# A change to a kernel

A Trainium2 kernel in Tile. Each change is traced through the code before it is run; then its result is given, and at the end why.

## The inputs

From the reference program:

~~~python
D_MODEL = 2048
BATCH = 1
SEQ = 512
DEPTH = 1
CHUNK = 64
EPS = 1e-6
MIN_FORGET = 1e-30
A_VAL = 128
A_KEY = 128
A_VW = D_MODEL // 2
A_HEADS = A_VW // A_VAL
A_KW = A_HEADS * A_KEY
B_WIDTH = D_MODEL // 2
B_WINDOWS = (2, 4, 8, 16)
B_GROUPS = len(B_WINDOWS)
B_GW = B_WIDTH // B_GROUPS
IN_SIZES = (A_KW, A_KW, A_VW, A_VW, B_WIDTH, B_WIDTH, D_MODEL, D_MODEL)
IN_COLS = sum(IN_SIZES)
IN_SPLITS = [int(v) for v in np.cumsum(IN_SIZES)[:-1]]
kernel_name = "hybrid_hgrn2_pool_gated_trunk"
_drawn_inputs = setup_inputs
def setup_inputs(seed: int = 0) -> dict:
    key = jax.random.key(seed)
    ks = jax.random.split(key, 16)
    nrm = jax.random.normal
    f32 = jnp.float32
    return {
        "x": nrm(ks[0], (BATCH, SEQ, D_MODEL), f32),
        "c": nrm(ks[1], (BATCH, D_MODEL), f32),
        "w_ada": nrm(ks[2], (DEPTH, D_MODEL, 3 * D_MODEL), f32) * (0.5 * D_MODEL ** -0.5),
        "b_ada": nrm(ks[3], (DEPTH, 3 * D_MODEL), f32) * 0.02,
        "norm_pre": 1.0 + 0.1 * nrm(ks[4], (DEPTH, D_MODEL), f32),
        "norm_post": 1.0 + 0.1 * nrm(ks[5], (DEPTH, D_MODEL), f32),
        "w_in": nrm(ks[6], (DEPTH, D_MODEL, IN_COLS), f32) * D_MODEL ** -0.5,
        "lower_bounds": nrm(ks[7], (DEPTH, A_KW), f32),
        "hgrn_norm": 1.0 + 0.1 * nrm(ks[8], (DEPTH, A_VW), f32),
        "pool_w": nrm(ks[9], (DEPTH, B_GROUPS, B_GW, B_GW), f32) * B_GW ** -0.5,
        "pool_scale": 1.0 + 0.1 * nrm(ks[10], (DEPTH, B_WIDTH), f32),
        "w_proj_a": nrm(ks[11], (DEPTH, A_VW, D_MODEL), f32) * A_VW ** -0.5,
        "w_proj_b": nrm(ks[12], (DEPTH, B_WIDTH, D_MODEL), f32) * B_WIDTH ** -0.5,
        "w_out": nrm(ks[13], (DEPTH, D_MODEL, D_MODEL), f32) * D_MODEL ** -0.5,
    }
def setup_inputs(seed=0):
    import zlib
    import numpy as np
    out = dict(_drawn_inputs(seed))
    spreads = {}
    factors = {}
    for name, (base, spread) in spreads.items():
        noise = np.random.default_rng([zlib.crc32(name.encode()), seed]).standard_normal(out[name].shape)
        drawn = base * np.exp(spread * noise) if base else spread * noise
        out[name] = __import__('jax').numpy.asarray(drawn.astype(out[name].dtype))
    for name, factor in factors.items():
        out[name] = (out[name] * factor).astype(out[name].dtype)
    return out
~~~

## The kernel

This version passes the check below.

~~~python
from contextlib import ExitStack, nullcontext
from itertools import cycle
import concourse.bass as bass
import concourse.tile as tile
from concourse import mybir
from concourse.masks import make_identity
from concourse._compat import with_exitstack
F32 = mybir.dt.float32
F32R = mybir.dt.float32r
I32 = mybir.dt.int32
AF = mybir.ActivationFunctionType
ALU = mybir.AluOpType
P = 128
D = 2048
S = 512
KT = D // P
TT = S // P
NH = 8
EPS = 1e-6
MIN_FORGET = 1e-30
CH = 64
LN_SPLIT = 2.0**50
D0, D1, D2, D3, D4, D5, D6 = 20, 10, 12, 10, 6, 5, 6
WINDOWS = (2, 4, 8, 16)
OFF_Q, OFF_F, OFF_V, OFF_ZA = 0, 1024, 2048, 3072
OFF_VB, OFF_ZB, OFF_GA, OFF_GB = 4096, 5120, 6144, 8192
@with_exitstack
def trunk(ctx, tc, x, c, w_ada, b_ada, norm_pre, norm_post, w_in, lower_bounds, hgrn_norm,
          pool_w, pool_scale, w_proj_a, w_proj_b, w_out, out):
    nc = tc.nc
    x, w_ada, w_in, out = x[0], w_ada[0], w_in[0], out[0]
    pool_w, w_proj_a, w_proj_b, w_out = pool_w[0], w_proj_a[0], w_proj_b[0], w_out[0]
    const = ctx.enter_context(tc.tile_pool(name="const", bufs=1))
    act = ctx.enter_context(tc.tile_pool(name="act", bufs=1))
    ring = ctx.enter_context(tc.tile_pool(name="ring", bufs=1))
    small = ctx.enter_context(tc.tile_pool(name="small", bufs=2))
    dram = ctx.enter_context(tc.tile_pool(name="dram", bufs=1, space=bass.MemoryType.DRAM))
    ps = ctx.enter_context(tc.tile_pool(name="ps", bufs=4, space=bass.MemoryType.PSUM))
    pg = ctx.enter_context(tc.tile_pool(name="pg", bufs=4, space=bass.MemoryType.PSUM))
    def t_h(name, dt=F32R):
        return act.tile([P, S], dt, tag="h", bufs=32, name=name)
    def t_s(name, dt=F32):
        return act.tile([P, S], dt, tag="s", bufs=32, name=name)
    def t_w(name, n=S, dt=F32):
        return act.tile([P, 528], dt, tag="w", bufs=10, name=name)[:, :n]
    def t_ps(name):
        return ps.tile([P, S], F32, tag="ps", name=name)
    def t_pg(name):
        return pg.tile([P, S], F32, tag="pg", name=name)
    last_load = [None]
    def load(dst, src):
        if last_load[0] is None:
            d = nc.sync.dma_start(dst, src)
        else:
            with tc.issue_after(last_load[0]):
                d = nc.sync.dma_start(dst, src)
        last_load[0] = ins_of(d)
    last_hi, last_w = [None], [None]
    turn = cycle((0, 1))
    def ins_of(d):
        return getattr(d, "ins", d)
    in_order, last_mm = [False], [None]
    def matmul(o, lhsT, rhs, start, stop):
        if in_order[0] and last_mm[0] is not None:
            with tc.issue_after(last_mm[0]):
                d = nc.tensor.matmul(o, lhsT, rhs, start=start, stop=stop)
        else:
            d = nc.tensor.matmul(o, lhsT, rhs, start=start, stop=stop)
        last_mm[0] = ins_of(d)
    def transpose(o, src):
        with tc.issue_after(last_mm[0]):
            last_mm[0] = ins_of(nc.tensor.transpose(o, src, ident))
    steps, wait, heads_done = [], [0], []
    def tick(n=1):
        wait[0] -= n
        while steps and wait[0] <= 0:
            try:
                wait[0] += next(steps[0])
            except StopIteration:
                steps.pop(0)
        if not steps:
            wait[0] = 0
    def finish_heads(n):
        while steps and len(heads_done) < n:
            tick(1)
    ident = const.tile([P, P], F32, name="ident")
    make_identity(nc, ident)
    ones = const.tile([P, P], F32, name="ones")
    nc.vector.memset(ones, 1.0)
    ones_v = const.tile([P, P], F32R, name="ones_v")
    nc.vector.tensor_scalar(ones_v, ones, 1.0 / P, None, op0=ALU.mult)
    eps_t = const.tile([P, 1], F32, name="eps_t")
    nc.vector.memset(eps_t, EPS)
    scan_mask = const.tile([P, S], F32, name="scan_mask")
    nc.vector.memset(scan_mask, 1.0)
    nc.vector.memset(scan_mask.rearrange("p (c t) -> p c t", t=CH)[:, :, 0:1], 0.0)
    inv_pos = const.tile([P, 16], F32, name="inv_pos")
    for i in range(16):
        nc.gpsimd.memset(inv_pos[:, i:i + 1], 1.0 / (i + 1))
    def band_mask(name, step, lo, hi, m, nb):
        t = const.tile([P, nb * m], F32, name=name)
        nc.gpsimd.memset(t, 1.0)
        v = t.rearrange("p (b r) -> p b r", r=m)
        nc.gpsimd.affine_select(out=v, in_=v, compare_op=ALU.is_ge, fill=0.0, base=-lo,
                                pattern=[[-step, nb], [0, m]], channel_multiplier=1)
        nc.gpsimd.affine_select(out=v, in_=v, compare_op=ALU.is_ge, fill=0.0, base=hi,
                                pattern=[[step, nb], [0, m]], channel_multiplier=-1)
        return t
    masks = {m: [band_mask(f"mask_{m}_{i}", 4 * m, i * m, i * m + m - 1, (3 - i) * m, P // (4 * m)) for i in range(3)]
             for m in (2, 8)}
    mask_pair = const.tile([P, P], F32, name="mask_pair")
    for i in range(2):
        nc.gpsimd.tensor_copy(mask_pair.rearrange("p (b two) -> p b two", two=2)[:, :, i], band_mask(f"mask_pair_{i}", 2, 0, i, 1, CH))
    vec_in = const.tile([96, P], F32, name="vec_in")
    R_C, R_NP, R_SH, R_SC, R_LB, R_HN, R_PS, NR = 0, 16, 32, 48, 64, 72, 80, 88
    for r0, r1, src in (
        (R_C, R_NP, c), (R_NP, R_SH, norm_pre), (R_SH, R_LB, b_ada[:, 0:2 * D]),
        (R_LB, R_HN, lower_bounds), (R_HN, R_PS, hgrn_norm), (R_PS, NR, pool_scale),
    ):
        nc.scalar.dma_start(vec_in[r0:r1, :], src.rearrange("o (r p) -> (o r) p", p=P))
    def w_piece(name, src, k0, nk, c0, n, eng=None):
        raw = ring.tile([P, nk, n], F32, tag="raw", bufs=4, name=f"{name}_raw")
        load(raw, src[k0 * P:(k0 + nk) * P, c0:c0 + n].rearrange("(k p) n -> p k n", p=P))
        hi = ring.tile([P, nk, n], F32R, tag="whi", bufs=4, name=f"{name}_hi")
        lo = ring.tile([P, nk, n], F32R, tag="wlo", bufs=4, name=f"{name}_lo")
        last_w[0] = ins_of(nc.scalar.copy(hi, raw))
        (eng or (nc.gpsimd if steps and next(turn) else nc.vector)).tensor_sub(lo, raw, hi.bitcast(F32))
        return hi, lo
    def split(name, src, alloc, eng=None):
        hi, lo = alloc(f"{name}_hi", F32R), alloc(f"{name}_lo", F32R)
        last_hi[0] = ins_of(nc.scalar.copy(hi, src))
        (eng or nc.vector).tensor_sub(lo, src, hi.bitcast(F32))
        return hi, lo
    def mm3(o, wh, wl, xh, xl, first, last):
        matmul(o, wh, xh, first, False)
        matmul(o, wh, xl, False, False)
        matmul(o, wl, xh, False, last)
        if in_order[0]:
            tick()
    vp = t_pg("vec_ps")
    nc.tensor.transpose(vp[:, :NR], vec_in[:NR, :], ident[:NR, :NR])
    vec = const.tile([P, NR], F32, name="vec")
    nc.vector.tensor_copy(vec, vp[:, :NR])
    c_act = const.tile([P, KT], F32, name="c_act")
    nc.scalar.activation(c_act, vec[:, R_C:R_NP], AF.Silu)
    lb_raw = vec[:, R_LB:R_HN]
    lb = const.tile([P, NH], F32, name="lb")
    oml = const.tile([P, NH], F32, name="oml")
    lb_e = const.tile([P, NH], F32, name="lb_e")
    lb_r = const.tile([P, NH], F32, name="lb_r")
    lb_m = const.tile([P, NH], F32, name="lb_m")
    nc.vector.tensor_copy(lb_m, lb_raw)
    nc.vector.tensor_sub(lb_e, lb_raw, lb_m)
    nc.scalar.activation(lb_e, lb_e, AF.Exp)
    nc.vector.reciprocal(lb_r, lb_e)
    nc.vector.tensor_mul(lb_e, lb_e, lb_r)
    nc.vector.tensor_sub(lb, lb_e, lb_e)
    nc.vector.tensor_scalar(oml, lb, -1.0, 1.0, op0=ALU.mult, op1=ALU.add)
    ada_acc = {}
    def ada_sum(k, k0, n, src):
        if k < 2:
            ada_acc[k0, k] = t_w(f"ada_acc_{k0}_{k}", n)
        acc = ada_acc[k0, k % 2]
        if k < 2:
            nc.vector.tensor_scalar(acc, src, c_act[:, k:k + 1], None, op0=ALU.mult)
        else:
            nc.vector.scalar_tensor_tensor(acc, src, c_act[:, k:k + 1], acc, op0=ALU.mult, op1=ALU.add)
        if k == KT - 1:
            nc.vector.tensor_add(acc, acc, ada_acc[k0, 0])
            ada_acc[k0] = acc
    def ada(k0, nk, rows=range(KT)):
        n = 2 * nk * P
        for k in rows:
            a = (t_h(f"ada_{k0}_{k}", F32) if k0 < 4 else t_s(f"ada_{k0}_{k}"))[:, :n]
            load(a.rearrange("p (s n) -> p s n", s=2),
                 w_ada[k * P:(k + 1) * P, 0:2 * D].rearrange("p (s n) -> p s n", s=2)[:, :, k0 * P:(k0 + nk) * P])
            ada_sum(k, k0, n, a)
    for kr in range(0, KT, 4):
        a0 = ring.tile([P, 4, 2, P], F32, tag="raw", bufs=4, name=f"ada_0_{kr}")
        for i in range(2):
            load(a0[:, :, i], w_ada[kr * P:(kr + 4) * P, i * D:i * D + P].rearrange("(r p) n -> p r n", p=P))
        for r in range(4):
            ada_sum(kr + r, 0, 2 * P, a0[:, r].rearrange("p s n -> p (s n)"))
    xq = [[t_s(f"x_{t}_{j}") for j in range(4)] for t in range(TT)]
    for t in range(TT):
        for j in range(4):
            load(xq[t][j], x[t * P:(t + 1) * P, j * S:(j + 1) * S])
    def rstd_of(ssum, n, tag, r):
        v = small.tile([P, 1], F32, tag=f"{tag}_v", name=f"{tag}_v")
        r0 = small.tile([P, 1], F32, tag=f"{tag}_r", name=f"{tag}_r")
        y = small.tile([P, 1], F32, tag=f"{tag}_y", name=f"{tag}_y")
        nc.vector.tensor_scalar(v, ssum, 1.0 / n, EPS, op0=ALU.mult, op1=ALU.add)
        nc.scalar.activation(r0, v, AF.Sqrt)
        nc.vector.reciprocal(r0, r0)
        nc.vector.scalar_tensor_tensor(y, r0, r0, v, op0=ALU.mult, op1=ALU.mult)
        nc.vector.tensor_scalar(y, y, -0.5, 1.5, op0=ALU.mult, op1=ALU.add)
        nc.vector.tensor_mul(r, r0, y)
    g_base = const.tile([P, KT], F32, name="g_base")
    nc.vector.scalar_tensor_tensor(g_base, vec[:, R_SC:R_LB], 1.0, vec[:, R_NP:R_SH], op0=ALU.add, op1=ALU.mult)
    warm = small.tile([P, 1], F32, tag="warm", name="warm")
    nc.scalar.activation(warm, lb_e[:, 0:1], AF.Sqrt)
    ssx = const.tile([P, TT, 4], F32, name="ssx")
    rx = const.tile([P, TT], F32, name="rx")
    diag = [const.tile([P, P], F32, name=f"diag_{t}") for t in range(TT)]
    with tc.high_priority():
        for t in range(TT):
            for j in range(4):
                junk = t_w(f"junk_{t}_{j}")
                nc.scalar.activation(junk, xq[t][j], AF.Square, accum_out=ssx[:, t, j:j + 1])
            s1 = small.tile([P, 1], F32, tag="s1", name=f"ssx_{t}")
            nc.vector.reduce_sum(s1, ssx[:, t], axis=mybir.AxisListType.X)
            rstd_of(s1, D, "rx", rx[:, t:t + 1])
            rx_done = nc.vector.tensor_scalar(diag[t], ident, rx[:, t:t + 1], None, op0=ALU.mult)
    hh, hl = [None] * KT, [None] * KT
    def make_h(k0, nk):
        acc = ada_acc[k0]
        mp = t_pg(f"mod_ps_{k0}")
        for i in range(2 * nk):
            nc.tensor.matmul(mp[:, i:i + 1], acc[:, i * P:(i + 1) * P], ones[:, 0:1], start=True, stop=True)
        sh = const.tile([P, nk], F32, name=f"sh_{k0}")
        g = const.tile([P, nk], F32, name=f"g_{k0}")
        for r in range(nk):
            k = k0 + r
            nc.scalar.activation(g[:, r:r + 1], mp[:, nk + r:nk + r + 1], AF.Identity,
                                 scale=vec[:, R_NP + k:R_NP + k + 1], bias=g_base[:, k:k + 1])
            nc.scalar.activation(sh[:, r:r + 1], mp[:, r:r + 1], AF.Identity, bias=vec[:, R_SH + k:R_SH + k + 1])
        for r in range(nk):
            k = k0 + r
            tp = t_pg(f"xT_{k}")
            for t in range(TT):
                o, xs = tp[:, t * P:(t + 1) * P], xq[t][k // 4][:, (k % 4) * P:(k % 4 + 1) * P]
                if k < 4:
                    nc.tensor.matmul(o, xs, diag[t], start=True, stop=True)
                else:
                    nc.tensor.transpose(o, xs, ident)
            hf = t_w(f"hf_{k}")
            nc.scalar.activation(hf, tp, AF.Identity, scale=g[:, r:r + 1], bias=sh[:, r:r + 1])
            hh[k], hl[k] = split(f"h_{k}", hf, t_h, nc.gpsimd)
    def cols(name, src, k0, nk, c0, xh, xl, outs, k_first, k_last, eng=None):
        cols_mm(w_piece(name, src, k0, nk, c0, P * len(outs), eng), k0, nk, xh, xl, outs, k_first, k_last)
    def cols_mm(w, k0, nk, xh, xl, outs, k_first, k_last):
        wh, wl = w
        for m, o in enumerate(outs):
            for r in range(nk):
                k = k0 + r
                mm3(o, wh[:, r, m * P:(m + 1) * P], wl[:, r, m * P:(m + 1) * P],
                    xh[k], xl[k], k == k_first, k == k_last)
    def proj2(name, src, nk, c0, xh, xl, outs):
        for k0 in range(0, nk, 4):
            cols(f"{name}_{k0}", src, k0, 4, c0, xh, xl, outs, 0, nk - 1)
    def in2(name, c0):
        outs = [t_ps(f"{name}_ps0"), t_ps(f"{name}_ps1")]
        proj2(name, w_in, KT, c0, hh, hl, outs)
        return outs
    a_raw, q_t, v_t = [None] * NH, [None] * NH, [[None] * TT for _ in range(2)]
    def evac_f(h, p):
        a_raw[h] = t_s(f"a_{h}")
        nc.scalar.copy(a_raw[h], p)
    def evac_q(h, p):
        q_t[h] = t_s(f"q_{h}")
        nc.scalar.activation(q_t[h], p, AF.Silu)
    def v_half(i):
        outs = [t_ps(f"v_{i}_ps{t}") for t in range(TT)]
        for k0 in range(0, KT, 2):
            wh, wl = w_piece(f"v_{i}_{k0}", w_in, k0, 2, OFF_V + i * S, S)
            for r in range(2):
                k = k0 + r
                for t in range(TT):
                    sl = slice(t * P, (t + 1) * P)
                    matmul(outs[t], hh[k][:, sl], wh[:, r], k == 0, False)
                    matmul(outs[t], hh[k][:, sl], wl[:, r], False, False)
                    matmul(outs[t], hl[k][:, sl], wh[:, r], False, k == KT - 1)
                    tick()
        for t in range(TT):
            v_t[i][t] = t_s(f"v_{i}_{t}")
            if t % 2:
                nc.scalar.copy(v_t[i][t], outs[t])
            else:
                nc.vector.tensor_copy(v_t[i][t], outs[t])
    y_dram = [dram.tile([NH, P, S], F32, name="ya_dram"), dram.tile([NH, P, S], F32, name="yb_dram")]
    sz_a = [None] * NH
    o_sb = [None] * NH
    def hgrn(h):
        lb_h, oml_h = lb[:, h:h + 1], oml[:, h:h + 1]
        sg = t_w(f"sg_{h}")
        nc.scalar.activation(sg, a_raw[h], AF.Sigmoid)
        kk = t_w(f"k_{h}")
        nc.scalar.activation(kk, a_raw[h], AF.Sigmoid, scale=-1.0)
        nc.vector.tensor_scalar(kk, kk, oml_h, None, op0=ALU.mult)
        nc.vector.tensor_scalar(sg, sg, oml_h, lb_h, op0=ALU.mult, op1=ALU.add)
        nc.vector.tensor_scalar(sg, sg, MIN_FORGET, None, op0=ALU.max)
        l1 = t_w(f"l1_{h}")
        nc.vector.tensor_scalar(l1, sg, 1.0 / LN_SPLIT, None, op0=ALU.min)
        nc.vector.tensor_scalar(sg, sg, 1.0 / LN_SPLIT, None, op0=ALU.max)
        nc.scalar.activation(l1, l1, AF.Ln, scale=LN_SPLIT)
        nc.scalar.activation(sg, sg, AF.Ln)
        nc.vector.tensor_add(l1, l1, sg)
        v2 = lambda t: t.rearrange("p (b two) -> p b two", two=2)
        kp, qp = t_w(f"kp_{h}"), t_w(f"qp_{h}")
        nc.scalar.activation(v2(kp)[:, :, 0], v2(l1)[:, :, 1], AF.Exp, scale=0.5)
        nc.scalar.activation(v2(kp)[:, :, 1], v2(l1)[:, :, 1], AF.Exp, scale=-0.5)
        q = q_t[h]
        nc.vector.tensor_mul(v2(qp)[:, :, 0], v2(q)[:, :, 0], v2(kp)[:, :, 1])
        nc.vector.tensor_mul(v2(qp)[:, :, 1], v2(q)[:, :, 1], v2(kp)[:, :, 0])
        nc.vector.tensor_mul(kp, kk, kp)
        L = sg
        nc.vector.tensor_tensor_scan(L, scan_mask, l1, 0.0, op0=ALU.mult, op1=ALU.add)
        sd = t_w(f"sd_{h}")
        nc.gpsimd.memset(sd, 0.0)
        sc = sd.rearrange("p (c t) -> p c t", c=TT)
        def quarter_operands(m):
            nb = P // (4 * m)
            E = t_w(f"E_{h}_{m}")
            Er, Lr = (t.rearrange("p (b r) -> p b r", r=m) for t in (E, L))
            nc.vector.tensor_sub(Er, Lr[:, :, m - 1:m].to_broadcast([P, S // m, m]), Lr)
            nc.scalar.activation(E, E, AF.Exp)
            nc.vector.tensor_mul(E, kk, E)
            qs = []
            for half in range(2):
                qt = t_w(f"qs_{h}_{m}_{half}", 384)
                sl = slice(half * 256, half * 256 + 256)
                Lv, qv = (t[:, sl].rearrange("p (c b n) -> p c b n", c=2, n=4 * m) for t in (L, q))
                dst = [qt.rearrange("p (c t) -> p c t", c=2)[:, :, c0:c0 + w * 32].rearrange("p c (b n) -> p c b n", n=w * m)
                       for c0, w in ((0, 3), (96, 2), (160, 1))]
                for i in range(3):
                    nc.vector.tensor_sub(dst[i], Lv[:, :, :, (i + 1) * m:],
                                         Lv[:, :, :, (i + 1) * m - 1:(i + 1) * m].to_broadcast([P, 2, nb, (3 - i) * m]))
                nc.scalar.activation(qt, qt, AF.Exp)
                for i in range(3):
                    nc.vector.tensor_mul(dst[i], qv[:, :, :, (i + 1) * m:], dst[i])
                qs.append(qt)
            return E, qs
        def quarter_scores(m, E, qs):
            nb = P // (4 * m)
            for half in range(2):
                o = t_pg(f"lv_{h}_{m}_{half}")[:, :384].rearrange("p (c t) -> p c t", c=2)
                for c in range(2):
                    cc = 2 * half + c
                    matmul(o[:, c], E[:, cc * P:(cc + 1) * P], qs[half][:, c * 192:(c + 1) * 192], True, True)
                sv = sc[:, 2 * half:2 * half + 2].rearrange("p c (b n) -> p c b n", n=4 * m)
                for i, (c0, w) in enumerate(((0, 3), (96, 2), (160, 1))):
                    nc.vector.copy_predicated(
                        sv[:, :, :, (i + 1) * m:],
                        masks[m][i].rearrange("p (b n) -> p b n", n=w * m).bitcast(I32).unsqueeze(1).to_broadcast([P, 2, nb, w * m]),
                        o[:, :, c0:c0 + w * 32].rearrange("p c (b n) -> p c b n", n=w * m))
        E2 = quarter_operands(2)
        yield D0
        po = t_pg(f"po_{h}")
        for cc in range(TT):
            sl = slice(cc * P, (cc + 1) * P)
            matmul(po[:, sl], kp[:, sl], qp[:, sl], True, True)
        nc.vector.copy_predicated(sc, mask_pair.bitcast(I32).unsqueeze(1).to_broadcast([P, TT, P]),
                                  po.rearrange("p (c t) -> p c t", c=TT))
        E8 = quarter_operands(8)
        yield D1
        quarter_scores(2, *E2)
        m = 32
        Lv, qv, kv = (t.rearrange("p (b two r) -> p b two r", two=2, r=m) for t in (L, q, kk))
        ref = Lv[:, :, 0, m - 1:m].to_broadcast([P, 8, m])
        E = t_w(f"E_{h}_{m}")
        Ev = E.rearrange("p (two b r) -> p two b r", two=2, r=m)
        nc.vector.tensor_sub(Ev[:, 0], ref, Lv[:, :, 0, :])
        nc.vector.tensor_sub(Ev[:, 1], Lv[:, :, 1, :], ref)
        nc.scalar.activation(E, E, AF.Exp)
        nc.vector.tensor_mul(Ev[:, 0], kv[:, :, 0, :], Ev[:, 0])
        nc.vector.tensor_mul(Ev[:, 1], qv[:, :, 1, :], Ev[:, 1])
        Lc = L.rearrange("p (c t) -> p c t", t=CH)
        T = Lc[:, :, CH - 1]
        R = t_w(f"R_{h}")
        nc.vector.tensor_sub(R.rearrange("p (c t) -> p c t", t=CH), Lc[:, :, CH - 1:CH].to_broadcast([P, 8, CH]), Lc)
        nc.scalar.activation(R, R, AF.Exp)
        G = small.tile([P, 2, 8], F32, tag="G", name=f"G_{h}")
        nc.gpsimd.memset(G, 0.0)
        T4 = T.rearrange("p (a b) -> p a b", b=4)
        G4 = G[:, 0].rearrange("p (a b) -> p a b", b=4)
        nc.gpsimd.tensor_copy(G4[:, :, 0], T4[:, :, 1])
        nc.gpsimd.tensor_copy(G4[:, :, 3], T4[:, :, 2])
        nc.gpsimd.tensor_copy(G[:, 1, 2:3], T[:, 3:4])
        nc.gpsimd.tensor_add(G[:, 1, 1:2], G[:, 1, 2:3], T[:, 2:3])
        nc.gpsimd.tensor_add(G[:, 1, 0:1], G[:, 1, 1:2], T[:, 1:2])
        nc.gpsimd.tensor_copy(G[:, 1, 5:6], T[:, 4:5])
        nc.gpsimd.tensor_add(G[:, 1, 6:7], G[:, 1, 5:6], T[:, 5:6])
        nc.gpsimd.tensor_add(G[:, 1, 7:8], G[:, 1, 6:7], T[:, 6:7])
        nc.scalar.activation(G, G, AF.Exp)
        A = t_w(f"A_{h}")
        nc.scalar.activation(A, L, AF.Exp)
        nc.vector.tensor_mul(A, q, A)
        nc.vector.tensor_mul(R, kk, R)
        yield D2
        quarter_scores(8, *E8)
        def scaled(dst, src, c0, g):
            nc.vector.tensor_mul(dst.rearrange("p (c t) -> p c t", t=CH),
                                 src[:, c0 * CH:c0 * CH + dst.shape[1]].rearrange("p (c t) -> p c t", t=CH),
                                 G[:, g, c0:c0 + dst.shape[1] // CH].unsqueeze(2).to_broadcast([P, dst.shape[1] // CH, CH]))
        X, Y = t_w(f"X_{h}"), t_w(f"Y_{h}")
        scaled(Y[:, 0:256], R, 0, 1)
        scaled(Y[:, 256:512], A, 4, 1)
        scaled(X[:, 0:128], R, 0, 0)
        scaled(X[:, 128:256], A, 2, 0)
        scaled(X[:, 256:384], R, 4, 0)
        scaled(X[:, 384:512], A, 6, 0)
        yield D3
        pair = t_pg(f"lv_{h}_32").rearrange("p (e c t) -> p e c t", e=2, c=TT)
        for cc in range(TT):
            sl = slice(cc * CH, (cc + 1) * CH)
            matmul(pair[:CH, 0, cc], E[:, sl], E[:, 256 + cc * CH:256 + (cc + 1) * CH], True, True)
            matmul(pair[:CH, 1, cc], R[:, cc * P:cc * P + CH], A[:, cc * P + CH:(cc + 1) * P], True, True)
        sv = sd.rearrange("p (c b two r) -> p c b two r", c=TT, two=2, r=m)
        for b in range(2):
            nc.vector.tensor_copy(sv[b * CH:b * CH + m, :, b, 1, :], pair[b * m:(b + 1) * m, 0, :, b * m:(b + 1) * m])
        nc.vector.tensor_copy(sc[:CH, :, CH:], pair[:CH, 1])
        far = t_pg(f"far_{h}")
        matmul(far[:, 0:128], X[:, 0:128], X[:, 128:256], True, True)
        matmul(far[:, 128:256], X[:, 256:384], X[:, 384:512], True, True)
        for i in range(2):
            transpose(far[:, 256 + i * P:256 + (i + 1) * P], Y[:, i * P:(i + 1) * P])
        so = t_w(f"so_{h}")
        nc.scalar.copy(so, far)
        yield D4
        V = [v_t[h // 4][t][:, (h % 4) * P:(h % 4 + 1) * P] for t in range(TT)]
        sp = t_pg(f"state_{h}")[:, :P]
        for i in range(2):
            matmul(sp, so[:, 256 + i * P:256 + (i + 1) * P], V[i], i == 0, i == 1)
        st = t_w(f"state_{h}_sb", P)
        nc.scalar.copy(st, sp)
        yield D5
        op = t_pg(f"o_{h}")
        matmul(op[:, 0:128], V[0], sd[:, 0:128], True, False)
        matmul(op[:, 128:256], V[0], so[:, 0:128], False, False)
        matmul(op[:, 128:256], V[1], sd[:, 128:256], False, False)
        matmul(op[:, 256:384], V[2], sd[:, 256:384], False, False)
        matmul(op[:, 384:512], V[2], so[:, 128:256], False, False)
        matmul(op[:, 384:512], V[3], sd[:, 384:512], False, False)
        matmul(op[:, 256:512], st, Y[:, 256:512], False, True)
        o = t_s(f"o_{h}")
        nc.scalar.copy(o, op)
        sq = t_w(f"sq_{h}")
        nc.scalar.activation(sq, op, AF.Square)
        sqh, sql = split(f"sq_{h}", sq, lambda name, dt: t_w(name, S, dt))
        yield D6
        ms = t_pg(f"ms_{h}")
        matmul(ms, ones_v, sqh, True, False)
        matmul(ms, ones_v, sql, False, True)
        nc.scalar.activation(sq, ms, AF.Sqrt, bias=eps_t)
        nc.vector.reciprocal(sq, sq)
        nc.vector.tensor_mul(o, o, sq)
        o_sb[h] = o
        heads_done.append(h)
    def gate_a(h, p):
        sz = t_w(f"sza_{h}")
        nc.scalar.activation(sz, p, AF.Silu)
        sz_a[h] = sz
    def finish_a(h):
        y = o_sb[h]
        nc.vector.scalar_tensor_tensor(y, y, vec[:, R_HN + h:R_HN + h + 1], sz_a[h], op0=ALU.mult, op1=ALU.mult)
        nc.gpsimd.dma_start(y_dram[0][h], y)
    pooled = [None] * NH
    def pool_tile(i, p):
        w = WINDOWS[i // 2]
        v = t_w(f"vb_{i}", 528)
        nc.vector.memset(v[:, 0:16], 0.0)
        nc.scalar.copy(v[:, 16:528], p)
        cur, n, lo = v, 1, 0
        while n < w:
            nxt = t_w(f"vb_{i}_{n}", 528)
            lo += n
            nc.vector.tensor_add(nxt[:, lo:528], cur[:, lo:528], cur[:, lo - n:528 - n])
            cur, n = nxt, 2 * n
        if w > 1:
            nc.vector.scalar_tensor_tensor(cur[:, 16:16 + w - 1], cur[:, 16:16 + w - 1], float(w),
                                           inv_pos[:, 0:w - 1], op0=ALU.mult, op1=ALU.mult)
        pl = t_w(f"pl_{i}")
        nc.vector.scalar_tensor_tensor(pl, cur[:, 16:528], 1.0 / w, v[:, 16:528], op0=ALU.mult, op1=ALU.subtract)
        pooled[i] = split(f"pl_{i}", pl, t_s)
    def pool_group(gi, zp):
        hi, lo = w_piece(f"pw_{gi}", pool_w[gi], 0, 2, 0, 256)
        for m in range(2):
            i = 2 * gi + m
            sz = t_w(f"szb_{i}")
            nc.scalar.activation(sz, zp[m], AF.Silu)
            mx = t_pg(f"mix_{i}")
            for k in range(2):
                ph, pl = pooled[2 * gi + k]
                mm3(mx, hi[:, k, m * P:(m + 1) * P], lo[:, k, m * P:(m + 1) * P], ph, pl, k == 0, k == 1)
            y = t_w(f"yb_{i}")
            nc.vector.scalar_tensor_tensor(y, mx, vec[:, R_PS + i:R_PS + i + 1], sz, op0=ALU.mult, op1=ALU.mult)
            nc.gpsimd.dma_start(y_dram[1][i], y)
    gate = [None] * 4
    def gate_rows(j, k):
        if k == 0:
            gate[j] = t_w(f"gate_{j}")
        t = t_w(f"gw_{j}_{k}")
        load(t, w_ada[k * P:(k + 1) * P, 2 * D + j * S:2 * D + (j + 1) * S])
        if k == 0:
            nc.vector.tensor_scalar(gate[j], t, c_act[:, 0:1], None, op0=ALU.mult)
        else:
            nc.vector.scalar_tensor_tensor(gate[j], t, c_act[:, k:k + 1], gate[j], op0=ALU.mult, op1=ALU.add)
    def gate_finish(j):
        acc = gate[j]
        br = t_w(f"bg_{j}")
        load(br[0:1, :], b_ada[:, 2 * D + j * S:2 * D + (j + 1) * S])
        nc.vector.tensor_add(acc[0:1, :], acc[0:1, :], br[0:1, :])
        np_b = t_w(f"npost_{j}")
        load(np_b, norm_post[:, j * S:(j + 1) * S].to_broadcast([P, S]))
        gp = t_pg(f"gate_ps_{j}")
        matmul(gp, ones, acc, True, True)
        nc.vector.tensor_mul(acc, gp, np_b)
    A = [(OFF_F, 4), (OFF_Q, 2)]
    B = [(OFF_F + S, 4), (OFF_Q + 256, 2)]
    gp = nc.gpsimd
    def banks(name):
        return [t_ps(f"{name}_{i}") for i in range(4)], [t_pg(f"{name}_{i}") for i in range(4, 6)]
    saved = {"A": [None] * 6, "B": [None] * 6}
    def w_part(name, k0, k1):
        return [w_piece(f"{name}_{k0}_{i}", w_in, k0, k1 + 1 - k0, c0, n * P, gp)
                for i, (c0, n) in enumerate({"A": A, "B": B}[name])]
    def mm_part(name, w, banks_, k0, k1, k_first, k_last):
        for i in range(2):
            cols_mm(w[i], k0, k1 + 1 - k0, hh, hl, banks_[i], k_first, k_last)
    def spill(name, banks_):
        for i, p in enumerate(banks_[0] + banks_[1]):
            if saved[name][i] is None:
                saved[name][i] = t_s(f"saved_{name}_{i}")
                nc.scalar.copy(saved[name][i], p)
            else:
                nc.vector.tensor_add(saved[name][i], p, saved[name][i])
    def x_scale(j):
        for t in range(TT):
            nc.scalar.activation(xq[t][j], xq[t][j], AF.Copy, scale=rx[:, t:t + 1])
    runs = [("A", (0, 0), (1, 2)), ("B", (0, 0), (1, 2), (3, 4)), ("A", (3, 4), (5, 6)), ("B", (5, 6), (7, 8)),
            ("A", (7, 8), (9, 10)), ("B", (9, 10), (11, 12)), ("A", (11, 12), (13, 14), (15, 15)), ("B", (13, 14), (15, 15))]
    chunks = [(r[0], k0, k1, r[1][0], r[-1][1]) for r in runs for k0, k1 in r[1:]]
    H0, H1 = range(KT // 2), range(KT // 2, KT)
    ada_at = {0: [(1, range(KT))], 1: [(3, H0)], 2: [(3, H1)], 3: [(5, H0)], 4: [(5, H1)], 5: [(7, H0)], 6: [(7, H1)],
              7: [(9, H0)], 8: [(9, H1)], 9: [(11, H0)], 10: [(11, H1)], 11: [(13, H0)], 12: [(13, H1)], 13: [(15, range(KT))]}
    h_at = {0: 0, 1: 1, 3: 3, 5: 5, 7: 7, 9: 9, 11: 11, 13: 13, 14: 15}
    scale_at = {2: 1, 5: 2, 9: 3}
    w_next = w_part("A", 0, 0)
    for n, (name, k0, k1, k_first, k_last) in enumerate(chunks):
        w, w_ins = w_next, last_w[0]
        for k, rows in ada_at.get(n, ()):
            with tc.issue_after(ins_of(rx_done)):
                ada(k, 1 if k == 15 else 2, rows)
        if n + 1 < len(chunks):
            w_next = w_part(*chunks[n + 1][:3])
        if n in h_at:
            with tc.issue_after(w_ins) if n > 1 else nullcontext():
                make_h(h_at[n], 1 if h_at[n] in (0, 15) else 2)
        if n in scale_at:
            with tc.issue_after(last_hi[0]):
                x_scale(scale_at[n])
        if k0 == k_first:
            p = banks(f"g0_{n}")
        mm_part(name, w, p, k0, k1, k_first, k_last)
        if k1 == k_last:
            spill(name, p)
    for i in range(4):
        a_raw[i], a_raw[4 + i] = saved["A"][i], saved["B"][i]
    for i in range(2):
        for n, q in ((i, saved["A"][4 + i]), (2 + i, saved["B"][4 + i])):
            q_t[n] = q
            nc.scalar.activation(q, q, AF.Silu)
    in_order[0] = True
    v_half(0)
    steps += [hgrn(h) for h in range(4)]
    for h in (4, 6):
        o2 = in2(f"q{h}", OFF_Q + h * P)
        evac_q(h, o2[0]); evac_q(h + 1, o2[1])
    v_half(1)
    steps += [hgrn(h) for h in range(4, NH)]
    for gi in range(4):
        o2 = in2(f"vb{gi}", OFF_VB + gi * 256)
        pool_tile(2 * gi, o2[0]); pool_tile(2 * gi + 1, o2[1])
        o2 = in2(f"zb{gi}", OFF_ZB + gi * 256)
        pool_group(gi, o2)
    for h in range(0, NH, 2):
        o2 = in2(f"za{h}", OFF_ZA + h * P)
        gate_a(h, o2[0]); gate_a(h + 1, o2[1])
        if h < 6:
            finish_heads(h + 2)
            finish_a(h); finish_a(h + 1)
    sig = [[None] * KT, [None] * KT]
    for b, off in ((0, OFF_GA), (1, OFF_GB)):
        for m in range(0, KT, 2):
            o2 = in2(f"g{b}_{m}", off + m * P)
            if (b, m) == (0, 2):
                finish_heads(NH)
                finish_a(6); finish_a(7)
            for n in range(4):
                i = (b * KT + m) * 2 + n
                gate_rows(i // KT, i % KT)
            if (m + 2) % 8 == 0:
                gate_finish((b * KT + m) // 8)
            for r in range(2):
                sig[b][m + r] = t_s(f"sig{b}_{m + r}")
                nc.scalar.activation(sig[b][m + r], o2[r], AF.Sigmoid)
    yh, yl = [[None] * NH, [None] * NH], [[None] * NH, [None] * NH]
    for b in range(2):
        for k in range(NH):
            y = t_w(f"y{b}_{k}")
            nc.gpsimd.dma_start(y, y_dram[b][k])
            yh[b][k], yl[b][k] = split(f"y{b}_{k}", y, t_h)
    mh, ml = [None] * KT, [None] * KT
    for m in range(0, KT, 2):
        pa = [t_ps(f"pa_{m}"), t_ps(f"pa_{m + 1}")]
        proj2(f"pa{m}", w_proj_a, NH, m * P, yh[0], yl[0], pa)
        pb = [t_pg(f"pb_{m}"), t_pg(f"pb_{m + 1}")]
        proj2(f"pb{m}", w_proj_b, NH, m * P, yh[1], yl[1], pb)
        for r in range(2):
            sa, sb = sig[0][m + r], sig[1][m + r]
            nc.vector.tensor_mul(sa, pa[r], sa)
            nc.vector.tensor_mul(sb, pb[r], sb)
            mg = t_w(f"mg_{m + r}")
            nc.vector.tensor_add(mg, sa, sb)
            mh[m + r], ml[m + r] = split(f"m_{m + r}", mg, t_s)
    og = [[None] * 4 for _ in range(TT)]
    xr = [[None] * 4 for _ in range(TT)]
    ss = [const.tile([P, 4], F32, name=f"ss_{t}") for t in range(TT)]
    def out_cols(j, split_k, done):
        alloc = t_ps if j % 2 == 0 else t_pg
        outs = [alloc(f"out_{j}_{t}") for t in range(TT)]
        def mm(t, k, r, w):
            sl = slice(t * P, (t + 1) * P)
            matmul(outs[t], mh[k][:, sl], w[0][:, r], k == 0, False)
            matmul(outs[t], mh[k][:, sl], w[1][:, r], False, False)
            matmul(outs[t], ml[k][:, sl], w[0][:, r], False, k == KT - 1)
        piece = lambda k: w_piece(f"wo_{j}_{k}", w_out, k, 2, j * S, S)
        for k in range(0, split_k, 2):
            w = piece(k)
            for t in range(TT):
                for r in range(2):
                    mm(t, k + r, r, w)
        rest = [(k, piece(k)) for k in range(split_k, KT, 2)]
        for t in range(TT):
            for k, w in rest:
                for r in range(2):
                    mm(t, k + r, r, w)
            junk = t_w(f"ojunk_{j}_{t}")
            nc.scalar.activation(junk, outs[t], AF.Square, accum_out=ss[t][:, j:j + 1])
            og[t][j] = t_h(f"og_{t}_{j}", F32)
            nc.vector.tensor_mul(og[t][j], outs[t], gate[j])
            done(t)
    def finish(t):
        s1 = small.tile([P, 1], F32, tag="s1", name=f"s1_{t}")
        nc.vector.reduce_sum(s1, ss[t], axis=mybir.AxisListType.X)
        ro = small.tile([P, 1], F32, tag="ro", name=f"ro_{t}")
        rstd_of(s1, D, "ro", ro)
        for j in range(4):
            if j == 0:
                nc.gpsimd.tensor_scalar(og[t][j], og[t][j], ro, 1.0, op0=ALU.mult, op1=ALU.mult)
                nc.gpsimd.tensor_add(og[t][j], og[t][j], xr[t][j])
            else:
                nc.vector.scalar_tensor_tensor(og[t][j], og[t][j], ro, xr[t][j], op0=ALU.mult, op1=ALU.add)
            nc.sync.dma_start(out[t * P:(t + 1) * P, j * S:(j + 1) * S], og[t][j])
    for j in range(3):
        out_cols(j, KT, lambda t: None)
    for t in range(TT):
        for j in range(4):
            xr[t][j] = t_h(f"xr_{t}_{j}", F32)
            nc.gpsimd.dma_start(xr[t][j], x[t * P:(t + 1) * P, j * S:(j + 1) * S])
    out_cols(3, KT // 2, finish)
_INS = ["x", "c", "w_ada", "b_ada", "norm_pre", "norm_post", "w_in", "lower_bounds", "hgrn_norm",
        "pool_w", "pool_scale", "w_proj_a", "w_proj_b", "w_out"]
_OUTS = [((1, 512, 2048), "float32")]
def kernel(**inputs):
    import numpy as _np
    import concourse.bacc as _bacc
    import concourse.tile as _tile
    from concourse import mybir as _mybir
    from concourse.bass_utils import run_bass_kernel_spmd as _run
    nc = _bacc.Bacc("TRN2", target_bir_lowering=False, num_devices=1)
    arrays, args = {}, []
    for name in _INS:
        a = _np.ascontiguousarray(inputs[name])
        arrays[f"in_{name}_dram"] = a
        args.append(nc.dram_tensor(f"in_{name}_dram", a.shape, _mybir.dt.from_np(a.dtype), kind="ExternalInput").ap())
    for i, (shape, dtype) in enumerate(_OUTS):
        dt = _mybir.dt.from_np(_np.dtype(dtype))
        args.append(nc.dram_tensor(f"out_{i}_dram", shape, dt, kind="ExternalOutput").ap())
    with _tile.TileContext(nc) as tc:
        trunk(tc, *args)
    r = _run(nc, [arrays], core_ids=[0])
    got = tuple(r.results[0][f"out_{i}_dram"] for i in range(len(_OUTS)))
    return got[0]
~~~

## The check

Each version is built for the chip and then run in the instruction-level simulator with its race detector on. The run must end, and the outputs must be finite and agree with the reference within bounds. A version can fail by a data race, a semaphore race, a deadlock, NaN or inf, wrong values, a read of memory that it has not written, or a refusal by the build. The simulator fills memory that was never written with NaN and refuses most reads of bytes that still belong to an earlier tile. Tile gives a tile its slot at its first write; tiles of one tag take their slots in the order in which the code first writes them, while other ready work may be reordered; a deadlock over slots is found when the kernel is built.

## Change 1, to the kernel above

~~~diff
--- before.py
+++ after.py
@@ -20,7 +20,8 @@
 MIN_FORGET = 1e-30
 CH = 64
 LN_SPLIT = 2.0**50
-D0, D1, D2, D3, D4, D5, D6 = 20, 10, 12, 10, 6, 5, 6
+ZA_AT = 2
+D0, D1, D2, D3, D4, D5, D6 = 19, 10, 12, 10, 6, 5, 6
 WINDOWS = (2, 4, 8, 16)
 OFF_Q, OFF_F, OFF_V, OFF_ZA = 0, 1024, 2048, 3072
 OFF_VB, OFF_ZB, OFF_GA, OFF_GB = 4096, 5120, 6144, 8192
@@ -70,7 +71,7 @@
     def transpose(o, src):
         with tc.issue_after(last_mm[0]):
             last_mm[0] = ins_of(nc.tensor.transpose(o, src, ident))
-    steps, wait, heads_done = [], [0], []
+    steps, wait, heads_done, late = [], [0], [], []
     def tick(n=1):
         wait[0] -= n
         while steps and wait[0] <= 0:
@@ -214,9 +215,20 @@
     hh, hl = [None] * KT, [None] * KT
     def make_h(k0, nk):
         acc = ada_acc[k0]
+        def turned(k):
+            tp = t_pg(f"xT_{k}")
+            for t in range(TT):
+                o, xs = tp[:, t * P:(t + 1) * P], xq[t][k // 4][:, (k % 4) * P:(k % 4 + 1) * P]
+                if k < 4:
+                    nc.tensor.matmul(o, xs, diag[t], start=True, stop=True)
+                else:
+                    nc.tensor.transpose(o, xs, ident)
+            return tp
+        tp = turned(k0)
         mp = t_pg(f"mod_ps_{k0}")
-        for i in range(2 * nk):
-            nc.tensor.matmul(mp[:, i:i + 1], acc[:, i * P:(i + 1) * P], ones[:, 0:1], start=True, stop=True)
+        for r in range(nk):
+            for i in (nk + r, r):
+                nc.tensor.matmul(mp[:, i:i + 1], acc[:, i * P:(i + 1) * P], ones[:, 0:1], start=True, stop=True)
         sh = const.tile([P, nk], F32, name=f"sh_{k0}")
         g = const.tile([P, nk], F32, name=f"g_{k0}")
         for r in range(nk):
@@ -226,15 +238,10 @@
             nc.scalar.activation(sh[:, r:r + 1], mp[:, r:r + 1], AF.Identity, bias=vec[:, R_SH + k:R_SH + k + 1])
         for r in range(nk):
             k = k0 + r
-            tp = t_pg(f"xT_{k}")
-            for t in range(TT):
-                o, xs = tp[:, t * P:(t + 1) * P], xq[t][k // 4][:, (k % 4) * P:(k % 4 + 1) * P]
-                if k < 4:
-                    nc.tensor.matmul(o, xs, diag[t], start=True, stop=True)
-                else:
-                    nc.tensor.transpose(o, xs, ident)
             hf = t_w(f"hf_{k}")
             nc.scalar.activation(hf, tp, AF.Identity, scale=g[:, r:r + 1], bias=sh[:, r:r + 1])
+            if r + 1 < nk:
+                tp = turned(k + 1)
             hh[k], hl[k] = split(f"h_{k}", hf, t_h, nc.gpsimd)
     def cols(name, src, k0, nk, c0, xh, xl, outs, k_first, k_last, eng=None):
         cols_mm(w_piece(name, src, k0, nk, c0, P * len(outs), eng), k0, nk, xh, xl, outs, k_first, k_last)
@@ -344,6 +351,8 @@
                         masks[m][i].rearrange("p (b n) -> p b n", n=w * m).bitcast(I32).unsqueeze(1).to_broadcast([P, 2, nb, w * m]),
                         o[:, :, c0:c0 + w * 32].rearrange("p c (b n) -> p c b n", n=w * m))
         E2 = quarter_operands(2)
+        while late:
+            late.pop()()
         yield D0
         po = t_pg(f"po_{h}")
         for cc in range(TT):
@@ -442,10 +451,14 @@
         matmul(ms, ones_v, sqh, True, False)
         matmul(ms, ones_v, sql, False, True)
         nc.scalar.activation(sq, ms, AF.Sqrt, bias=eps_t)
-        nc.vector.reciprocal(sq, sq)
-        nc.vector.tensor_mul(o, o, sq)
-        o_sb[h] = o
-        heads_done.append(h)
+        def scale():
+            nc.vector.reciprocal(sq, sq)
+            nc.vector.tensor_mul(o, o, sq)
+            o_sb[h] = o
+            heads_done.append(h)
+        late.append(scale)
+        if h == NH - 1:
+            late.pop()()
     def gate_a(h, p):
         sz = t_w(f"sza_{h}")
         nc.scalar.activation(sz, p, AF.Silu)
@@ -503,8 +516,10 @@
         np_b = t_w(f"npost_{j}")
         load(np_b, norm_post[:, j * S:(j + 1) * S].to_broadcast([P, S]))
         gp = t_pg(f"gate_ps_{j}")
-        matmul(gp, ones, acc, True, True)
-        nc.vector.tensor_mul(acc, gp, np_b)
+        hi, lo = split(f"gate_{j}", acc, lambda name, dt: t_w(name, S, dt))
+        matmul(gp, ones_v, hi, True, False)
+        matmul(gp, ones_v, lo, False, True)
+        nc.vector.scalar_tensor_tensor(acc, gp, float(P), np_b, op0=ALU.mult, op1=ALU.mult)
     A = [(OFF_F, 4), (OFF_Q, 2)]
     B = [(OFF_F + S, 4), (OFF_Q + 256, 2)]
     gp = nc.gpsimd
@@ -573,17 +588,18 @@
         pool_tile(2 * gi, o2[0]); pool_tile(2 * gi + 1, o2[1])
         o2 = in2(f"zb{gi}", OFF_ZB + gi * 256)
         pool_group(gi, o2)
-    for h in range(0, NH, 2):
-        o2 = in2(f"za{h}", OFF_ZA + h * P)
-        gate_a(h, o2[0]); gate_a(h + 1, o2[1])
-        if h < 6:
-            finish_heads(h + 2)
-            finish_a(h); finish_a(h + 1)
     sig = [[None] * KT, [None] * KT]
     for b, off in ((0, OFF_GA), (1, OFF_GB)):
         for m in range(0, KT, 2):
+            if (b, m) == (0, ZA_AT):
+                for h in range(0, NH, 2):
+                    o2 = in2(f"za{h}", OFF_ZA + h * P)
+                    gate_a(h, o2[0]); gate_a(h + 1, o2[1])
+                    if h < 6:
+                        finish_heads(h + 2)
+                        finish_a(h); finish_a(h + 1)
             o2 = in2(f"g{b}_{m}", off + m * P)
-            if (b, m) == (0, 2):
+            if (b, m) == (0, ZA_AT + 2):
                 finish_heads(NH)
                 finish_a(6); finish_a(7)
             for n in range(4):
~~~

### Trace

1. The hunks, in order.
 - Constants: `ZA_AT = 2`; `D0` goes from 20 to 19, so one head lasts 19+10+12+10+6+5+6 = 68 ticks (was 69).
 - `late` list added.
 - `make_h`: `turned(k)` allocates `xT` (tag `pg`) before `mod_ps`; matmul columns are issued in the order `nk + r, r`.
 - `hgrn`: `late` is drained at the end of stage 0; the closing reciprocal and multiply become `scale()`, so `sq_h` (tag `w`) lives into the next head.
 - `gate_finish`: `split` into two `w` tiles, two F32R matmuls with `ones_v`, then a multiply by P.
 - The `za` loop moves into the gate loop at (0, 2); `finish_a(6)` and `finish_a(7)` move to (0, 4).

2. `make_h`, PSUM. Does the new order need more than the four `pg` slots? A run holds two through `banks`. `turned(k0)` takes a third and `mod_ps` a fourth. `tp = turned(k + 1)` comes after `nc.scalar.activation(hf, tp, ...)`, which frees the previous `xT`, and `mod_ps` is freed by the g and sh activations before it. Two plus two fits. Each mod column is a single start=True, stop=True matmul; clearing the bank's bits leaves earlier columns' data, as the Trainium skill's PSUM page says. For k < 4 `diag[t]` is written earlier, and `x_scale` still precedes the transposes for k of 4 and above.

3. `gate_finish`, values. `ones_v` holds 1/128 as F32R, and both matmuls accumulate hi and lo into one bank. `scalar_tensor_tensor(acc, gp, float(P), np_b, ...)` multiplies by 128 and by `np_b`; only one tensor input is in PSUM. Both matmul operands are F32R, as in the `ms` pair. At j = 3 the `w` tiles are 4 gates, `br`, `np_b`, hi and lo, eight in all. This holds.

4. `late`. Who fills `o_sb[h]` before `finish_a`? For h < 7, stage 0 of head h+1 runs `late.pop()()`; for h = 7 the list holds only its own closure and `if h == NH - 1` runs it. Each closure keeps its own `sq` and `o`. During stage 0 the `w` peak is sq, L, kk, kp, qp, sd, E2, two qs = 9, within 10 while nothing else is held.

5. The moved block brings up the question of where the heads stand when `gate_rows` first allocates. Tick arithmetic after `steps += [hgrn(h) for h in range(4)]`: tick 1 makes wait -1 and then 18, so head 0 enters stage 1 at tick 19 and ends at 68. Head h (h of 1 or more) starts at 68h, stage 1 at +19, stage 2 at +29, stage 3 at +41, stage 4 at +51, end at +68.
 `in2` is 4 pieces × 2 outs × 4 rows = 32 ticks; `v_half` is 16 × 4 = 64; `pool_group` is 4. So q4 is 1–32, q6 33–64, v_half(1) 65–128, and each pool group is 32+32+4 = 68, ending at 400.

6. Pool trips under the new period. `pool_tile` runs at 160, where head 2 started at 136: phase 24, live L, kk, sd, E2 trio, E8 trio = 9. The `vb` tiles need more than the one free slot, so they rely on `quarter_scores(2)` at tick 165 freeing three. That lies inside the `zb` in2, whose weights use `raw`, `whi` and `wlo`, and whose PSUM is the other two `ps` banks. Nothing on that path needs a `w` slot, so PE reaches it. All four groups have phase 24, and all clear.

7. First gate trip. `in2("g0_0")` takes ticks 401–432. Head 5 ends at 408 and head 6 starts there; its stage 1 is at 427 and its stage 2 at 437. At 432 the code runs `gate_rows(0, 0)` to `(0, 3)`.
 Stage 1 has issued `po`, freeing kp and qp, and has written `E8 = quarter_operands(8)`. Live in `w`: L, kk, sd, E_6_2, two qs of level 2, E_6_8, two qs of level 8 = 9 of `bufs=10`. `sq_5` was released at 408, and the `szb` and `yb` tiles drain.

8. `gw_0_0` is first written by `load(t, ...)` and takes the tenth slot. `nc.vector.tensor_scalar(gate[j], t, ...)` then needs an eleventh for `gate_0`. `gw_0_0` cannot be freed before that same instruction reads it. `gw_0_1` comes after `gate_0` in tag order and also has none.

9. What can free a slot? L and kk are read by stage 2, sd by later stages, the E8 trio by stage 3. The earliest are E2 and its qs, read by `quarter_scores(2, *E2)` at tick 437. Those matmuls go through `matmul`, which with `in_order[0]` sets `with tc.issue_after(last_mm[0])`, so they follow every matmul written before them. Ticks 433–437 are now the first five mm3 of `in2("za0", ...)`, the moved block.

10. Can those five mm3 run? They need `w_piece("za0_0", ...)`, loaded by `load`, and `load` uses `with tc.issue_after(last_load[0])`. The preceding load in the chain is `gw_0_3`, behind `gw_0_1` and `gw_0_2`. The cycle: the `gate_0` write and `gw_0_1` wait for a `w` slot; the slot waits for head 6's level-2 matmuls; those wait for the za0 mm3; these wait for the za0 weights; that load waits for `gw_0_3`, which waits for a slot.

11. Does freedom to reorder break it? Both edges are explicit ordering edges, and tag order is code order, so neither the load nor the matmuls can go ahead. A check against the earlier arrangement: with 69-tick heads, head 7 ended at 552 and `g0_0` at 560, so no head was running when gates were allocated. With the moved block and `D0 = 20`, head 6 would be at phase 18 at 432, with kp and qp still live but E8 unwritten: 8 live plus gate and one gw is 10. At 19 the phase is 24 and the count is 9 plus two.

12. Remaining places. Head 7 starts at 476: sq_6 plus eight plus `gate_0` would be exactly 10; `sza_2` at 496 would wait for tick 505 inside za4 with no `w`-bound load in front. The `s` tag has ample room at that point (about 15 of 32). These matter only beyond the stall.

13. Forecast. The values and PSUM order hold; the finding is a certain slot cycle on tag `w` at `gate_0`, independent of schedule, which the build should meet first as a deadlock. The residual doubt is the tick count and the slot accounting.

Verdict before the run: it deadlocks (chance of passing: 12 in 100).

### Result

The version deadlocked.

~~~text
DeadlockException: Deadlock detected!
Tile gate_0_5101 (needed by I-5104, InstTensorScalarPtr from kernel.py::508) is waiting for a slot of tag 'w' of pool 'act' (bufs=10); all of that tag's slots are held by E_6_2_4963, E_6_8_5066, gw_0_0_5102, k_6_4942, qs_6_2_0_4967, qs_6_2_1_4975, qs_6_8_0_5070, qs_6_8_1_5078, sd_6_4961, sg_6_4940.
If the tiles on a line above must be live at the same time, raise bufs= for their tag or give some of them another tag.
  line 696, in kernel: with _tile.TileContext(nc) as tc:
~~~

## Trying a fix

Steps 7 to 10 found this fault. The message's nine tiles of head 6 (`sg_6` is L) plus `gw_0_0` fill bufs=10, so `gate_0` has no slot. Deferring the first four rows past the moved `za` block keeps `D0 = 19` and `ZA_AT = 2`.

~~~diff
--- before.py
+++ after.py
@@ -603,6 +603,9 @@
                 finish_heads(NH)
                 finish_a(6); finish_a(7)
-            for n in range(4):
-                i = (b * KT + m) * 2 + n
+            i1 = (b * KT + m) * 2 + 4
+            i0 = i1 - 4
+            if b == 0 and m <= ZA_AT:
+                i0, i1 = 0, i1 if m == ZA_AT else 0
+            for i in range(i0, i1):
                 gate_rows(i // KT, i % KT)
             if (m + 2) % 8 == 0:
~~~

Rows 0 to 7 now follow `g0_2`, ticks 561 to 592; head 7 ends at 544, so only `sza_6` and `sza_7` sit beside `gate_0` and the rows. At 496 head 7 holds nine: `sza_2` takes the tenth, and `finish_a(2)` frees it for `sza_3`. Row 15 still precedes `gate_finish(0)`. The remaining risk is a later fault, in the changed gate sums or the moved block, that the deadlock hid. Chance of passing: 86 in 100.

The patched version passed the check.

The run confirms that the deferred rows remove the slot cycle, and that no second fault of the changed gate sums or the moved block stops this check; the patched version was not run on a chip. The patch cures the fault and keeps `D0 = 19` and `ZA_AT = 2`. It gives up the first four gate rows' place beside head 6. The hunks of the change, run together, are not proven singly.

## Why change 1 failed

The rule is that a tile which must wait for a slot cannot stand, in a load chain, ahead of weights whose matmuls have to run before the slot is freed. It comes from `tc.issue_after(last_load[0])` and `tc.issue_after(last_mm[0])` together with the tag's write order. Before the change, four `za` groups stood between the pool groups and the gates, so no head was live at the first gate row.

On a chip. The build stops while the instructions are being ordered, so no program exists and nothing reaches a chip.

The trace in hindsight. Steps 7 to 10 decided it, and they hold: the message lists the tiles that steps 7 and 8 counted, and step 10 gives the closing cycle, whose ordering edges come from the code. The first run settles the doubt in step 13 about the slot accounting. The patched version's pass fits steps 2 to 4, which foresaw no fault in the other hunks, though it tests them only together. Step 11's case of `D0 = 20` with the moved block is not run. Step 12's count with `gate_0` beside head 7 is not tested either, since the patched version writes `gate_0` after that head has ended.

To carry over. When a block that advances interleaved work by ticks is moved past the first write of a long-lived tile, recount which tiles of that tag are live at that tick. Then check whether the work that frees them is ordered behind a load that itself waits for a slot of the tag.
